# A change to a kernel

A Trainium2 kernel in raw Bass. Each change is traced through the code before it is run; then its result is given, and at the end why.

## The inputs

From the reference program:

~~~python
D_MODEL = 1024
BATCH = 1
SEQ = 512
DEPTH = 1
MIX_WIDTH = D_MODEL
CONV_WIDTH = MIX_WIDTH // 2
CONV_GROUPS = 8
CONV_K = 3
MLSTM_HEADS = 4
MLSTM_V_DIM = (MIX_WIDTH - CONV_WIDTH) // MLSTM_HEADS
MLSTM_QK_DIM = MLSTM_V_DIM // 2
CHUNK = 128
D_FF = 2816
FFN_RESIDUAL_SCALE = 0.5
EPS = 1e-6
NEG_INF = -1e30
IN_SIZES = (CONV_WIDTH, CONV_WIDTH, CONV_WIDTH,
            MLSTM_HEADS * MLSTM_QK_DIM, MLSTM_HEADS * MLSTM_QK_DIM,
            MLSTM_HEADS * MLSTM_V_DIM, MLSTM_HEADS * MLSTM_V_DIM,
            2 * MLSTM_HEADS, 2 * MLSTM_HEADS)
W_IN_COLS = sum(IN_SIZES)
N_HEADS = 16
HEAD_DIM = D_MODEL // N_HEADS
D_ATTN = N_HEADS * HEAD_DIM
BLOCK_Q = 128
SB_SCALE = HEAD_DIM ** -0.5
POOL_WINDOWS = (2, 4, 8, 16)
N_POOL_GROUPS = len(POOL_WINDOWS)
D_POOL = D_MODEL
POOL_GROUP_DIM = D_POOL // N_POOL_GROUPS
SPLITS = (D_ATTN, D_ATTN, D_ATTN, D_ATTN, D_POOL, D_POOL, D_MODEL, D_MODEL)
IN_COLS = sum(SPLITS)
_drawn_inputs = setup_inputs
def setup_inputs(seed=0):
    out = dict(first_inputs(seed))
    for name, value in second_inputs(seed + 1).items():
        if name != "x":
            out[name + "_2"] = value
    return out
def setup_inputs(seed=0):
    import zlib
    import numpy as np
    out = dict(_drawn_inputs(seed))
    spreads = {}
    factors = {'conv_b': 4.475,
     'gate_i_bias': 8.0,
     'mlstm_norm': 3.189,
     'norm_ffn2_post': 3.614,
     'norm_gain_2': 8.0,
     'b_ada_2': 8.0,
     'pool_scale_2': 8.0}
    for name, (base, spread) in spreads.items():
        noise = np.random.default_rng([zlib.crc32(name.encode()), seed]).standard_normal(out[name].shape)
        drawn = base * np.exp(spread * noise) if base else spread * noise
        out[name] = __import__('jax').numpy.asarray(drawn.astype(out[name].dtype))
    for name, factor in factors.items():
        out[name] = (out[name] * factor).astype(out[name].dtype)
    return out
~~~

## The kernel

This version passes the check below. Parts that the changes do not touch are left out, as marked.

~~~python
import concourse.bass as bass
from concourse import mybir
from contextlib import ExitStack
fp32 = mybir.dt.float32
f32r = mybir.dt.float32r
bf16 = mybir.dt.bfloat16
ALU = mybir.AluOpType
ACT = mybir.ActivationFunctionType
AX = mybir.AxisListType
P = 128
T = 512
TB = T // P
D = 1024
KD = D // P
FF = 2816
KF = FF // P
SLOT = 2048
CB = SLOT // KD
EPS = 1e-6
NEG = -1e30
ORDER = [7, 6, 5, 4, 2, 3, 0, 1]
PAIR = [6, 4, 2, 0]
COLS = slice(0, T // 2), slice(T // 2, T)
HEADS = 4
DK = 64
DV = 128
CONV = 512
QO, KO, VO, OO, GO = 3 * CONV, 3 * CONV + 256, 3 * CONV + 512, 3 * CONV + 1024, 3 * CONV + 1536
PAIRS = 8
# ... lines 30 to 36 stand in the diff
PRODS = 7
S_F1I = 0
S_F1O = S_F1I + 2 * PLAIN[0]
S_MIX = S_F1O + NFO
S_MO = S_MIX + 12
S_F2I = S_MO + 4
S_F2O = S_F2I + 2 * PLAIN[1]
# ... lines 44 to 88 left out
ADA = 3 * D // 4
BANK1, BANK2, BANK5 = (0, 1), 4, 5
# ... lines 91 to 99 left out
ATT_DVE = {0: [("Q", 0, 0), ("sum", 1), ("gate",), ("Q", 0, 1), ("lo", 0, 0), ("V",)], 1: [("Q", 0, 2)],
# ... lines 101 to 104 left out
class Chain:
# ... lines 106 to 112 left out
    def link(self, instruction):
        self.n += 1
        at = self.base + self.n
        if self.i is not None:
            at = self.i * self.per + at
        instruction.then_inc(self.sem, 1)
        self.engine.wait_ge(self.sem, at)
def program(nc, a, out):
    with ExitStack() as ctx:
# ... lines 122 to 126 left out
        xT = sb("xT", [P, KD, T])
        ah = sb("ah", [P, KD, T], f32r)
        al = sb("al", [P, KD, T], f32r)
# ... lines 130 to 132 left out
        sq = sb("sq", [P, 2, T])
        rstd = sb("rstd", [P, T])
        r4 = sb("r4", [P, TB])
        acc = sb("acc", [P, T])
# ... lines 137 to 139 left out
        ones = sb("ones", [P, P])
# ... lines 141 to 145 left out
        par = sb("par", [P, P])
        gbias = sb("gbias", [P, 1])
        gw = sb("gw", [P, KD, 16])
        sc = sb("sc", [P, KD])
# ... lines 150 to 157 left out
        with ExitStack() as phase:
            hid = sb("hid", [P, KF, T], where=phase)
# ... lines 160 to 168 left out
            sh = sb("sh", [P, 3, KD // 2, T // 2], f32r, where=phase)
            sl = sb("sl", [P, 3, KD // 2, T // 2], f32r, where=phase)
# ... lines 171 to 257 left out
        ps = ctx.enter_context(nc.psum_tensor("ps", [P, 8, T], fp32))
        raw_full = [sem(f"raw_full{i}") for i in range(2)]
        hi_done, lo_done, hi_front = sem("hi_done"), sem("lo_done"), sem("hi_front")
        raw_first, hi_first, lo_first = sem("raw_first"), sem("hi_first"), sem("lo_first")
        slot_used = sem("slot_used")
        x_in, par_in = [sem(f"x_in{b}") for b in range(TB)], sem("par_in")
        gates_in = sem("gates_in")
        const_done, par_cols, par_ready = sem("const_done"), sem("par_cols"), sem("par_ready")
        ident_done, gain_in, gain_ready, par_mm = sem("ident_done"), sem("gain_in"), sem("gain_ready"), sem("par_mm")
        xt_mm = sem("xt_mm")
        x_ready = sem("x_ready")
        x_act = sem("x_act")
        x_odd = sem("x_odd")
        sq_done, acc_step, sum_done = sem("sq_done"), sem("acc_step"), sem("sum_done")
        var_done, rstd_done, rb_done = sem("var_done"), sem("rstd_done"), sem("rb_done")
        bank_done = sem("bank_done")
        gt_done = sem("gt_done")
        t_done, ah_done, a_ready = sem("t_done"), sem("ah_done"), sem("a_ready")
        silu_done, hid_ready = sem("silu_done"), sem("hid_ready")
        raw_block = {name: sem(f"raw_{name}") for name in ("B11", "B12", "B21", "B22")}
        t_sum, p_hi, p_lo, p_used = sem("t_sum"), sem("p_hi"), sem("p_lo"), sem("p_used")
        xg_done, s_sum, s_hi, s_ready = sem("xg_done"), sem("s_sum"), sem("s_hi"), sem("s_ready")
# ... lines 280 to 286 left out
        sc_done, ada_step, ada_mm, mod_done = sem("sc_done"), sem("ada_step"), sem("ada_mm"), sem("mod_done")
# ... lines 288 to 308 left out
        ga_used, branch_read, out_front = sem("ga_used"), sem("branch_read"), sem("out_front")
# ... lines 310 to 314 left out
        col, n_par = {}, 0
# ... lines 316 to 347 left out
        X_DVE = 4
# ... lines 349 to 352 left out
        NORM = {0: 0, 1: 1, 2: 3, 3: 4, 4: 6, 5: 7, 6: 8, 7: 9}
# ... lines 354 to 418 left out
        def moving_of(f, name):
            low, high = slice(0, KD // 2), slice(KD // 2, KD)
# ... lines 421 to 429 left out
        def _(sp):
# ... lines 431 to 434 left out
            def load(n, source):
                w = raw[n % 2][:, :].rearrange("p (k c) -> p k c", k=source.shape[1])
                sp.dma_start(w, source).then_inc(raw_full[n % 2], 16)
# ... lines 438 to 441 left out
            def ffn(base_in, w_in, base_out, w_out):
                if base_in:
                    sp.wait_ge(lo_done, base_in - 1)
                    load(base_in, w_in[:, :, 0:CB])
                else:
                    w = raw[0][:, :].rearrange("p (k c) -> p k c", k=KD)
                    sp.dma_start(w[:, KD // 2:KD, :], w_in[:, KD // 2:KD, 0:CB]).then_inc(raw_first, 16)
                    sp.dma_start(w[:, 0:KD // 2, :], w_in[:, 0:KD // 2, 0:CB]).then_inc(raw_full[0], 16)
                    for b in range(2, TB):
                        x_block(b)
                if base_in:
# ... lines 453 to 464 stand in the diff
                def pair_blocks(i):
                    n = SEVEN_AT[f] - 1
                    gate = sp.snap(i * CB + PLAIN[f] * CB)
                    up = sp.snap(i * CB + (PLAIN[f] * CB + FF))
                    sp.wait_ge(p_lo, i * PRODS + (PRODS * n + 2))
                    block("B11", bass.ds(up, CB))
                    sp.wait_ge(t_sum, i * 4 + (4 * n + 3))
                    block("B12", bass.ds(gate, CB))
# ... lines 473 to 477 left out
                sp.wait_ge(lo_done, base_out - 1)
                block("B12", slice(c0, c0 + CB))
                block("B22", slice(c0, c0 + CB))
                sp.wait_ge(lo_done, base_out)
# ... lines 482 to 490 left out
                with sp.Fori(1, NFO // 2) as i:
                    chunk = [sp.snap(i * 4), sp.snap(i * 4 + 2)]
                    for j in range(2):
                        sp.wait_ge(lo_done, i * 2 + (base_out + j - 1))
                        load(base_out + j, w_out[:, bass.ds(chunk[j], 2), :])
                sp.wait_ge(lo_done, base_out + NFO - 2)
                load(base_out + NFO - 1, w_out[:, 2 * (NFO - 1):2 * NFO, :])
            ffn(S_F1I, W1I, S_F1O, W1O)
            for j, (p, kind, _) in enumerate(MIXER):
                n = S_MIX + j
                sp.wait_ge(lo_done, n - 1)
# ... lines 502 to 506 left out
            for j in range(4):
                sp.wait_ge(lo_done, S_MO + j - 1)
                load(S_MO + j, WMO[:, 2 * MIX_OUT[j]:2 * MIX_OUT[j] + 2, :])
            ffn(S_F2I, W2I, S_F2O, W2O)
            with sp.Fori(0, PAIRS) as p:
                at = [sp.snap(p * P + m * D) for m in range(4)]
                for j in range(2):
                    sp.wait_ge(lo_done, p * 2 + (S_ATT + j - 1))
# ... lines 515 to 649 left out
        def _(act):
# ... lines 651 to 655 left out
            def hi(n, i=0):
                step = landed[n] - landed[n - 2] if n >= 2 else 16
                act.wait_ge(raw_full[n % 2], i * step + landed[n])
                if n >= 2:
                    act.wait_ge(slot_used, i * 2 + (n - 1))
                nc.scalar.activation(wh[n % 2][:], raw[n % 2][:], ACT.Copy).then_inc(hi_done, 2 if n + 1 in AHEAD else 1)
# ... lines 662 to 664 left out
            def squares(stage, ready, banks=False):
                for j, k in enumerate(ORDER):
                    ready(j, k)
                    if stage == 6:
                        target = sq6(j)
                    elif j >= 2:
                        act.wait_ge(acc_step, ACC[stage] + max(1, j - 2))
                    elif stage:
                        act.wait_ge(*((acc_step, ACC[stage]) if j == 0 else (sum_done, NORM[stage])))
                    if stage != 6:
                        target = sq[:, j % 2, :]
                    source = xT[:, k, :] if not banks else ps[:, k, :] if k < 7 else h7[:]
                    nc.scalar.activation(target, source, ACT.Square).then_inc(sq_done, 1)
                    if stage == 5 and j == 1:
                        nc.scalar.activation(h6, ps[:, 6, :], ACT.Copy).then_inc(h6_done, 1)
            def root(stage, h=None):
                act.wait_ge(var_done, NORM[stage] + (h or 0) + 1)
                part = r4[:] if h is None else r4[:, 2 * h:2 * h + 2]
                nc.scalar.activation(part, part, ACT.Sqrt).then_inc(rstd_done, 1)
            def load_root(n):
                nc.scalar.activation(scrap[:, n:n + 1], zero1[:], ACT.Sqrt)
# ... lines 686 to 704 left out
            def carry_over(stage, last, gain, x_stage, pre_gain):
# ... lines 706 to 724 left out
                def high(h, q):
                    act.wait_ge(*((x_ready, XB[x_stage] + h + 1) if q == 0 else (x_odd, XO[x_stage] + 3 * h + q)))
                    for k in ORDER[2 * q:2 * q + 2]:
                        nc.scalar.activation(ah[:, k, COLS[h]], xT[:, k, COLS[h]], ACT.Copy, scale=pcol(pre_gain, k)).then_inc(ah_done, 1)
# ... lines 729 to 764 left out
            def gained_x(f, k):
                nc.scalar.activation(xg(f, k), xT[:, k, :], ACT.Copy, scale=pcol(("norm_ffn1_pre", "norm_ffn2_pre")[f], k)).then_inc(xg_done, 1)
            def ffn(f, stage, base_in, base_out, first):
                def unit(j, i=0):
                    act.wait_ge(hid_ready, i * 2 + (f * NFO + j + 1))
                    if j >= 2:
                        act.wait_ge(slot_used, i * 2 + (base_out + j - 1))
                    else:
                        act.wait_ge(p_used, PRODS * last + 3)
                    nc.scalar.activation(rh(j), hid[:, bass.ds(i * 4 + 2 * j, 2), :], ACT.Copy).then_inc(rhi_done, 1)
                first_pair = SEVEN_AT[f]
                last = first_pair + SEVEN[f] - 1
                def plain(i):
                    initial = isinstance(i, int) and i == 0
                    if initial and f:
                        act.wait_ge(slot_used, base_in)
                        hi_ahead(base_in + 3)
                        hi(base_in + 2)
                        for k in range(4):
# ... lines 784 to 793 stand in the diff
                    name = PRODUCTS[k]
                    if name in T_SUMS:
                        act.wait_ge(t_sum, i * 8 + (4 * n + T_SUMS[name]))
                    else:
                        act.wait_ge(raw_block[name], i * 32 + 16 * (n + 1))
                    nc.scalar.activation(ring_of(wh, f, k), weight_of(f, name), ACT.Copy).then_inc(p_hi, 1)
                def moving_sum(target, source):
                    act.wait_ge(s_sum, 4 * f + {"S1": 1, "S3": 2, "S2": 3, "S4": 4}[source])
                    at = {"S1": (1, 1), "S3": (1, 0), "S2": (0, 0), "S4": (0, 1)}[source]
                    nc.scalar.activation(target, xg_quarter(f, *at), ACT.Copy).then_inc(s_hi, 1)
                def pair(i, par, begin=False, end=False):
# ... lines 805 to 809 left out
                    def gate(h):
                        act.wait_ge(gate_ready, i * 4 + (2 * n + h + 1))
                        nc.scalar.activation(hid[:, bass.ds(i * 4 + 2 * (PLAIN[f] + par), 2), COLS[h]], (gate1, gate2)[h][:], ACT.Silu).then_inc(gate_silu, 1)
                    half = slice(0, SLOT // 2), slice(SLOT // 2, SLOT)
                    def out_half(k):
                        tile, at = base_out % 2, half[k]
                        act.wait_ge(raw_full[tile], landed[base_out])
                        nc.scalar.activation(wh[tile][:, at], raw[tile][:, at], ACT.Copy).then_inc(hi_done if k else hi_front, 1)
                    if begin:
                        act.wait_ge(slot_used, base_out)
# ... lines 820 to 822 left out
                    high(2, i, n)
                    high(3, i, n)
                    used(1)
                    if not begin:
                        act.wait_ge(half_done, i * 2 + n)
                    elif f:
                        act.wait_ge(half_done, n)
                    product(up1, BANK1[par % 2])
                    high(4, i, n)
# ... lines 832 to 840 stand in the diff
                    gate(0)
                    used(5)
                    if end:
                        out_half(0)
                    else:
                        high(0, i, n + 1)
                    gate(1)
                    used(6)
                    if end:
# ... lines 850 to 863 stand in the diff
                    pair(i, 0)
                    pair(i, 1)
                if SEVEN[f] % 2 == 0:
# ... lines 867 to 869 left out
                hi(base_out + 1)
                with act.Fori(0, 4) as i:
# ... lines 872 to 894 left out
                x_copy(0, q)
            for j in range(4, KD):
                turned_hi(1, j)
# ... lines 898 to 917 stand in the diff
                act.wait_ge(gates_in, 16 * 5)
                for q in range(4):
                    last = nc.scalar.activation(gh[:, :, 32 * q:32 * q + HEADS], gw[:, :, HEADS * q:HEADS * q + HEADS], ACT.Copy)
                last.then_inc(gw_hi, 1)
            ffn(0, 0, S_F1I, S_F1O, gates_hi)
            carry_over(1, S_MIX - 1, "norm_ffn1_post", 1, "norm_mix_pre")
# ... lines 924 to 927 left out
            def mixer_step(kind, *step):
# ... lines 929 to 948 left out
                elif kind == "prep":
# ... lines 950 to 954 left out
                    act.wait_ge(wk_free, WORK[("cols",)])
# ... lines 956 to 1132 left out
            def moving_sum(target, source, n):
                act.wait_ge(s_sum, 8 + n)
                nc.scalar.activation(target, source, ACT.Copy).then_inc(s_hi, 1)
# ... lines 1136 to 1269 left out
        def _(dve):
            chain = Chain(dve, dve_self)
            def lo(n, i=0):
                dve.wait_ge(hi_done, i * 2 + (n + 1))
                nc.vector.tensor_tensor(wl[n % 2][:], raw[n % 2][:], wh[n % 2][:].bitcast(fp32), ALU.subtract).then_inc(lo_done, 2 if n + 1 in AHEAD else 1)
            def lo_ahead(n):
                dve.wait_ge(ahead_hi, AHEAD[n])
                high, low = weights(n)
                nc.vector.tensor_tensor(low[:], raw[n % 2][:], high[:].bitcast(fp32), ALU.subtract)
            def inverse(stage, bank):
                dve.wait_ge(sum_done, NORM[stage] + 1)
                if stage in (0, 4):
                    chain.link(nc.vector.tensor_scalar(v4[:], ps[:, bank, 0:T:P], 1.0 / D, EPS, ALU.mult, ALU.add))
                    nc.vector.reciprocal(r4[:], v4[:]).then_inc(var_done, 1)
                    chain.link(nc.vector.tensor_scalar(v4[:], v4[:], EPS, None, ALU.mult))
                    return
                if stage == 5:
                    chain.link(nc.vector.scalar_tensor_tensor(r4[:], ps[:, bank, 0:T:P], 1.0 / D, v4[:], ALU.mult, ALU.add))
                else:
                    chain.link(nc.vector.tensor_scalar(r4[:], ps[:, bank, 0:T:P], 1.0 / D, EPS, ALU.mult, ALU.add))
                nc.vector.reciprocal(r4[:], r4[:]).then_inc(var_done, 1)
# ... lines 1291 to 1328 left out
            def carry_over(stage, last, gain, x_stage, pre, pre_gain, early):
# ... lines 1330 to 1335 left out
                def normed(h, q):
# ... lines 1337 to 1342 left out
                    spread = ps[:, (7, 5)[h], COLS[0]] if q == 0 else rstd[:, COLS[h]]
# ... lines 1344 to 1354 left out
                def low(h, q):
                    for j in (2 * q, 2 * q + 1):
                        k = ORDER[j]
                        dve.wait_ge(ah_done, READY[pre] + 8 * h + j + 1)
                        nc.vector.scalar_tensor_tensor(al[:, k, COLS[h]], xT[:, k, COLS[h]], pcol(pre_gain, k), ah[:, k, COLS[h]].bitcast(fp32),
                                                       ALU.mult, ALU.subtract).then_inc(a_ready, 1)
# ... lines 1361 to 1402 left out
            def add_squares(stage):
                for j in range(1, 7):
                    dve.wait_ge(sq_done, 8 * stage + j + 1)
                    dve.wait_ge(*((sum_done, NORM[stage]) if j == 1 else (acc_step, ACC[stage] + j - 1)))
                    nc.vector.tensor_tensor(acc[:], sq[:, 0, :] if j == 1 else acc[:], sq[:, j % 2, :], ALU.add).then_inc(acc_step, 1)
            def post_norm(stage, o, last, gain, x_stage):
                add_squares(stage)
                variance(stage, 7)
                def scaled(j):
                    if j >= 4:
                        dve.wait_ge(*((x_ready, XB[x_stage] + j // 2 - 1) if j % 2 == 0 else (x_odd, XO[x_stage] + j // 2 - 1)))
# ... lines 1414 to 1417 left out
                def added(j):
# ... lines 1419 to 1422 left out
                    nc.vector.tensor_tensor(xT[:, k, :], t_of(j), xT[:, k, :], ALU.add).then_inc(x_odd if j % 2 else x_ready, 1)
# ... lines 1424 to 1430 left out
            def ffn(f, stage, base_in, base_out, first):
                r2 = rstd[:].unsqueeze(1).to_broadcast([P, 2, T])
                r_half = [rstd[:, COLS[h]].unsqueeze(1).to_broadcast([P, 2, T // 2]) for h in range(2)]
                def unit(j, i=0):
                    dve.wait_ge(rhi_done, i * 2 + ((R_F1, R_F2)[f] + j + 1))
                    nc.vector.tensor_tensor(rl(j), hid[:, bass.ds(i * 4 + 2 * j, 2), :], rh(j).bitcast(fp32), ALU.subtract).then_inc(rlo_done, 1)
                first_pair = SEVEN_AT[f]
                last = first_pair + SEVEN[f] - 1
                def scaled_gate(i):
                    dve.wait_ge(slot_used, i * 2 + (base_in + 1))
                    bank = 6 if isinstance(i, int) and i == 0 else 0
                    nc.vector.tensor_tensor(gt, ps[:, bank:bank + 2, :], r2, ALU.mult).then_inc(gt_done, 1)
                def plain_hidden(i):
# ... lines 1444 to 1460 stand in the diff
                    nc.vector.tensor_tensor(ring_of(wl, f, k), weight_of(f, PRODUCTS[k]), ring_of(wh, f, k).bitcast(fp32), ALU.subtract).then_inc(p_lo, 1)
                def weight_sum(name, i, n, before=True):
                    if name == "T3" or before:
                        dve.wait_ge(p_lo, i * 2 * PRODS + (PRODS * n + {"T1": -2, "T2": -4, "T3": 2, "T4": 0}[name]))
                    for block in {"T1": ("B11", "B12"), "T2": ("B22",), "T3": (), "T4": ("B21",)}[name]:
                        dve.wait_ge(raw_block[block], i * 32 + 16 * (n + 1))
                    if name == "T4" or name == "T2":
                        dve.wait_ge(t_sum, i * 8 + (4 * n + (1 if name == "T2" else 2)))
                    target, left, right = {"T1": (t1, raw_of(f, "B12"), raw_of(f, "B11")), "T2": (t2, raw_of(f, "B22"), t1),
                                           "T3": (t1, raw_of(f, "B22"), raw_of(f, "B12")), "T4": (t4[:], raw_of(f, "B21"), t2)}[name]
                    nc.vector.tensor_tensor(target, left, right, ALU.subtract).then_inc(t_sum, 1)
                def moving_low(low, high, source, n):
                    dve.wait_ge(s_hi, 4 * f + n)
                    nc.vector.tensor_tensor(low, source, high.bitcast(fp32), ALU.subtract).then_inc(s_ready, 1)
                def hidden(i, par, h):
# ... lines 1476 to 1481 left out
                    else:
# ... lines 1483 to 1485 left out
                        nc.vector.tensor_tensor(at, ps[:, BANK1[par % 2], :].rearrange("p (c t) -> p c t", c=2), at, ALU.mult).then_inc(hid_ready, 1)
                def out_half(k):
                    tile, at = base_out % 2, slice(k * SLOT // 2, (k + 1) * SLOT // 2)
                    dve.wait_ge(*((hi_done, base_out + 1) if k else (hi_front, f + 1)))
                    part = nc.vector.tensor_tensor(wl[tile][:, at], raw[tile][:, at], wh[tile][:, at].bitcast(fp32), ALU.subtract)
                    if k:
                        part.then_inc(lo_done, 1)
                def pair(i, par, begin=False, end=False):
                    n = first_pair + par
                    def used(k):
                        dve.wait_ge(p_used, i * 2 * PRODS + (PRODS * n + k))
                    def join(tile, bank):
                        nc.vector.tensor_tensor(tile[:], ps[:, bank, :].rearrange("p (c t) -> p c t", c=2), tile[:], ALU.add).then_inc(joined, 1)
                    def scaled(tile, h):
# ... lines 1500 to 1506 stand in the diff
                        hidden(i, par - 1, 0)
                        low(2, i, n)
                        hidden(i, par - 1, 1)
# ... lines 1510 to 1519 stand in the diff
                    dve.wait_ge(copied, i * 6 + (3 * n + 3))
                    join(gate1, BANK5)
                    if not end:
                        weight_sum("T2", i, n + 1)
# ... lines 1524 to 1527 left out
                    join(gate2, BANK1[par % 2])
                    if not end:
                        low(0, i, n + 1)
                    scaled(gate2, 1)
                    if end:
                        out_half(0)
                    used(6)
# ... lines 1535 to 1564 stand in the diff
                with dve.Fori(1, (SEVEN[f] - 1) // 2) as i:
                    pair(i, 0)
                    pair(i, 1)
                if SEVEN[f] % 2 == 0:
                    pair(SEVEN[f] // 2 - 1, 0)
                pair((SEVEN[f] - 1) // 2, (SEVEN[f] - 1) % 2, end=True)
                lo(base_out + 1)
                def modulation(i, b):
                    cols = ada[:, bass.ds(i * ADA, ADA)]
# ... lines 1574 to 1585 left out
                if f:
                    dve.wait_ge(sc_done, 1)
# ... lines 1588 to 1604 left out
            dve.wait_ge(par_mm, 1)
            nc.vector.tensor_copy(par[:, 0:KD], ps[:, 7, 0:KD]).then_inc(gain_ready, 1)
# ... lines 1607 to 1615 left out
            first_lo(OTHER, hi_done, lo_done)
            for j in range(4, KD):
                turned_lo(0, j)
            for q in (0, 1):
                x_copy(0, q)
            for j in range(KD):
                turned_lo(1, j)
# ... lines 1623 to 1641 stand in the diff
                    cols = slice(32 * q, 32 * q + HEADS)
                    last = nc.vector.tensor_tensor(gl[:, :, cols], gw[:, :, HEADS * q:HEADS * q + HEADS],
                                                   gh[:, :, cols].bitcast(fp32), ALU.subtract)
                last.then_inc(gw_lo, 1)
# ... lines 1646 to 1648 left out
            def modulated():
# ... lines 1650 to 1652 left out
                nc.vector.tensor_tensor(gmod[:], gmod[:], par[:, col["norm_gain_2"]:col["norm_gain_2"] + 8], ALU.mult).then_inc(mod_done, 1)
# ... lines 1654 to 1656 left out
            def mixer_step(kind, *step):
                if kind == "spread":
                    inverse(2, 5)
                    dve.wait_ge(rb_done, NORM[2] + 1)
                    chain.link(nc.vector.tensor_copy(rstd[:], ps[:, 5, :]))
                    chain.link(nc.vector.tensor_tensor(rsq, rstd[:], rstd[:], ALU.mult))
                elif kind == "rows" and step[0] == 0:
                    dve.wait_ge(gate_mm, 1)
                    nc.vector.tensor_tensor(zrow, ps[:, 4, :], rstd[:], ALU.mult).then_inc(zr_done, 1)
# ... lines 1666 to 1760 left out
            for n, (p, what, during) in enumerate(MIXER):
# ... lines 1762 to 1768 left out
                sums, r2 = ps[:, b:b + 2, :], rstd[:].unsqueeze(1).to_broadcast([P, 2, T])
# ... lines 1770 to 1900 left out
            def att_round(r):
                ends = isinstance(r, int) and r in (0, PAIRS - 1)
                for s in range(16):
                    steps = ATT_DVE.get(s, [])
                    if ends and r == PAIRS - 1 and s == 15:
                        steps = steps[::-1]
# ... lines 1907 to 1974 left out
            low, high = slice(0, KD // 2), slice(KD // 2, KD)
            def whole_quarter(target, rows, h):
                chain.link(nc.vector.tensor_tensor(target, ah[:, rows, COLS[h]].bitcast(fp32), al[:, rows, COLS[h]].bitcast(fp32), ALU.add))
            def moving_sum(target, left, right, op, n):
                nc.vector.tensor_tensor(target, left, right, op).then_inc(s_sum, 1)
                dve.wait_ge(s_sum, 8 + n)
            def moving_low(target, source, top, n):
                dve.wait_ge(s_hi, 8 + n)
                nc.vector.tensor_tensor(target, source, top.bitcast(fp32), ALU.subtract).then_inc(s_ready, 1)
# ... lines 1984 to 2116 left out
        def _(pe):
# ... lines 2118 to 2121 left out
            def in_slot(n, i, banks, moving, steps=None, ready=None, free=None, used=None):
                for j, k in enumerate(ORDER):
                    if steps:
                        steps(j)
                    if j == 0:
                        if free:
                            free()
                        pe.wait_ge(lo_done, i * 2 + (n + 1))
                    if ready is not None:
                        pe.wait_ge(a_ready, READY[ready] + j + 1)
                    for c in range(2):
                        at = slice(k * CB + c * P, k * CB + (c + 1) * P)
                        last = three(ps[:, banks + c, :], (wh[n % 2][:, at], wl[n % 2][:, at]),
                                     (moving[0][:, k, :], moving[1][:, k, :]), j == 0, j == KD - 1)
                    if used and j < KD - 1:
                        last.then_inc(used, 1)
                last.then_inc(slot_used, 1)
# ... lines 2139 to 2165 left out
            def last_halves(n, moving, ready, o, stage):
                pe.wait_ge(lo_done, n + 1)
                pe.wait_ge(rlo_done, ready)
                for h in range(2):
                    for j, c in enumerate(ORDER):
# ... lines 2171 to 2176 left out
                        end.then_inc(bank_done if 8 * h + j < 15 else slot_used, 1)
# ... lines 2178 to 2182 left out
            def half_sums(stage, bank, h):
                o = HALVED[stage]
                for step in range(2):
                    if step == 0:
                        pe.wait_ge(acc_step, ACC[stage] + 2 * h + 2)
                    else:
                        pe.wait_ge(sq_done, 8 * stage + 4 * h + 4)
# ... lines 2190 to 2193 left out
                last.then_inc(sum_done, 1)
            def next_sums(o, bank):
# ... lines 2196 to 2200 left out
                last.then_inc(sum_done, 1)
            def half_spread(stage, bank, h):
                pe.wait_ge(rstd_done, NORM[stage] + h + 1)
                for b in range(2):
                    last = nc.tensor.transpose(ps[:, bank, b * P:(b + 1) * P], r4[:, 2 * h + b:2 * h + b + 1].to_broadcast([P, P]), ident[:])
                last.then_inc(rb_done, 1)
            def half_slot(n, h, j, banks):
                k = ORDER[j]
                high, low = weights(n)
                for c in range(2):
                    at = slice(k * CB + c * P, k * CB + (c + 1) * P)
                    last = three(ps[:, banks + c, COLS[h]], (high[:, at], low[:, at]),
                                 (ah[:, k, COLS[h]], al[:, k, COLS[h]]), j == 0, j == KD - 1)
                if h == 1 and j == KD - 1:
                    last.then_inc(slot_used, 1)
            def keep_busy(bank, n):
# ... lines 2217 to 2222 stand in the diff
                        pe.wait_ge(acc_step, ACC[stage] + 6)
                    else:
                        pe.wait_ge(sq_done, 8 * stage + 8)
                    source = acc[:] if step == 0 else sq[:, 1, :]
                    for b in range(TB):
                        last = nc.tensor.matmul(ps[:, bank, b * P:(b + 1) * P], source[:, b * P:(b + 1) * P], ones[:],
                                                start=step == 0 and b == 0, stop=step == 1 and b == TB - 1)
                last.then_inc(sum_done, 1)
            def spread(stage, bank):
                pe.wait_ge(rstd_done, NORM[stage] + 1)
                for b in range(TB):
                    last = nc.tensor.transpose(ps[:, bank, b * P:(b + 1) * P], r4[:, b:b + 1].to_broadcast([P, P]), ident[:])
                last.then_inc(rb_done, 1)
            def modulation_sums(part):
                for j in range(4 * part, 4 * part + 4):
# ... lines 2238 to 2244 stand in the diff
                    if name in S_READY:
                        pe.wait_ge(s_ready, 4 * f + (4 if f == 2 else S_READY[name]))
                    if name in ("T2", "B22", "T3"):
                        pe.wait_ge(copied, i * 6 + (3 * n + ("T2", "B22", "T3").index(name) + 1))
# ... lines 2249 to 2255 stand in the diff
                        for kk in range(KD // 2):
                            for part in range(2):
                                nc.tensor.matmul(ps[:, bank, COLS[nb]], ring_of(wh, f, k)[:, kk, nb * P:(nb + 1) * P], (high, low)[part][:, kk, :],
                                                 start=name in OPENS and nb == 0 and kk == 0 and part == 0, stop=False, skip_group_check=True)
                    pe.wait_ge(p_lo, i * 2 * PRODS + (PRODS * n + k + 1))
                    for nb in range(2):
                        for kk in range(KD // 2):
# ... lines 2263 to 2268 stand in the diff
                        for j in range(KD):
                            if h == 0 and j in (0, 4):
                                pe.wait_ge((lo_first, lo_done)[j // 4], 1)
                            pe.wait_ge(a_ready, KD * h + j + 1)
                            half_slot(base_in, h, j, 6)
                            if h == 0 and j == 3:
                                turn_x(1, range(4))
# ... lines 2276 to 2298 stand in the diff
                    pe.wait_ge(lo_done, base_in + 2)
                    for j in range(KD):
                        pe.wait_ge(a_ready, READY[pre] + j + 1)
                        half_slot(base_in, 0, j, 6)
# ... lines 2303 to 2305 left out
                        if j % 2:
                            if j == 1:
                                pe.wait_ge(ev_done, 8 * 1 + 7)
                                pe.wait_ge(hid_ready, PLAIN[0])
# ... lines 2310 to 2321 left out
                    def sums_and_spread(j):
                        if j == 0:
                            pe.wait_ge(acc_step, ACC[4] + 2)
                            next_sums(1, 4)
                        elif j == 2:
                            spread(stage, 4)
                    in_slot(base_in + 2, 0, 0, (ah, al), steps=sums_and_spread)
                    pe.wait_ge(hid_ready, NFO + 1)
# ... lines 2330 to 2339 stand in the diff
                if SEVEN[f] % 2:
                    products(f, SEVEN[f] // 2, 0)
                def unit(j, i=0, **more):
                    out_slot(base_out + j, i, (rh(j), rl(j)), i * 2 + ((R_F1, R_F2)[f] + j + 1), **more)
                def free(c):
                    if c == 2:
                        pe.wait_ge(hid_ready, f * NFO + PLAIN[f])
# ... lines 2347 to 2350 left out
                    elif c == BANK1[1 - SEVEN[f] % 2]:
                        pe.wait_ge(hid_ready, (f + 1) * NFO)
# ... lines 2353 to 2379 left out
            nc.tensor.transpose(ps[:, 7, 0:KD], par_rows[0:KD, :], ident[0:KD, 0:KD]).then_inc(par_mm, 1)
# ... lines 2381 to 2466 left out
            for n, (p, what, during) in list(enumerate(MIXER))[2:]:
                if n >= 3:
                    pe.wait_ge(*evacuated[MIXER[n - 2][:2]])
                def steps(k):
# ... lines 2471 to 2532 left out
            def steps_of(j, r):
                def steps(k):
# ... lines 2535 to 2578 left out
            for j in range(8):
# ... lines 2580 to 2585 left out
                def turned(tile):
                    pe.wait_ge(ybl_done, tile + 1)
# ... lines 2588 to 2678 left out
~~~

## The check

Each version is built for the chip and then run in the instruction-level simulator with its race detector on. The run must end, and the outputs must be finite and agree with the reference within bounds. A version can fail by a data race, a semaphore race, a deadlock, NaN or inf, wrong values, a read of memory that it has not written, or a refusal by the build. The simulator fills memory that was never written with NaN and refuses most reads of bytes that still belong to an earlier tile. The race detector takes semaphore waits and drains, with what follows from them, as order. Queue order serves between TensorE's matmuls and transposes, except in the row-tile case below; on another engine it does not order a compute instruction's write after an earlier compute instruction's read, whatever the distance. It also counts as data races, when nothing orders them, two engines on one PSUM bank and 32-partition quadrant, reads included; two matmuls from different row tiles of one tiling mode into one bank and quadrant; and two Pool instructions in which different Q7 cores both read or both write the same 16 partitions, the cores being counted from each operand's start partition. A wait on an engine's compute instruction covers its earlier compute instructions. Most reads of SBUF or PSUM bytes last written under another tensor's name are refused, padding included.

## Change 1, to the kernel above

~~~diff
--- before.py
+++ after.py
@@ -30,7 +30,7 @@
 WINDOWS = (2, 4, 8, 16)
 ZSCALE = 0.125
 NFO = KF // 2
-PLAIN = (2, 2)
+PLAIN = (1, 2)
 SEVEN = tuple(NFO - n for n in PLAIN)
 GATED = 4
 PLAIN_AT, SEVEN_AT = (0, PLAIN[0]), (0, SEVEN[0], SEVEN[0] + SEVEN[1])
@@ -453,12 +453,10 @@
                     sp.wait_ge(lo_done, base_in)
                 load(base_in + 1, w_in[:, :, FF:FF + CB])
                 f = 1 if base_in else 0
-                with sp.Fori(1, PLAIN[f]) as i:
-                    gate, up = sp.snap(i * CB), sp.snap(i * CB + FF)
-                    sp.wait_ge(lo_done, i * 2 + (base_in - 1))
-                    load(base_in, w_in[:, :, bass.ds(gate, CB)])
-                    sp.wait_ge(lo_done, i * 2 + base_in)
-                    load(base_in + 1, w_in[:, :, bass.ds(up, CB)])
+                for i in range(1, PLAIN[f]):
+                    for j in range(2):
+                        sp.wait_ge(lo_done, 2 * i + (base_in + j - 1))
+                        load(base_in + 2 * i + j, w_in[:, :, i * CB + j * FF:(i + 1) * CB + j * FF])
                 def block(name, at):
                     row = (int(name[1]) - 1) * (KD // 2)
                     sp.dma_start(raw_of(f, name), w_in[:, row:row + KD // 2, at]).then_inc(raw_block[name], 16)
@@ -784,10 +782,13 @@
                             gained_x(f, k)
                     if initial:
                         root(stage)
-                        if not f:
-                            hi(base_in + 3)
-                        for k in range(4 if f else 3, KD):
+                        for k in range(4, KD):
                             gained_x(f, k)
+                    plain_silu(i)
+                def condition_silu():
+                    act.wait_ge(par_ready, 1)
+                    nc.scalar.activation(sc[:], par[:, col["c_2"]:col["c_2"] + KD], ACT.Silu).then_inc(sc_done, 1)
+                def plain_silu(i):
                     act.wait_ge(gt_done, i + (PLAIN_AT[f] + 1))
                     nc.scalar.activation(sg, gt, ACT.Silu).then_inc(silu_done, 1)
                 def high(k, i, n):
@@ -832,9 +833,14 @@
                     used(2)
                     product(gate2, BANK5)
                     high(5, i, n)
+                    if begin and not f:
+                        root(stage)
                     used(3)
                     product(gate1, BANK1[par % 2])
                     high(6, i, n)
+                    if begin and not f:
+                        plain_silu(0)
+                        condition_silu()
                     if end:
                         unit(0)
                         unit(1)
@@ -850,14 +856,36 @@
                         out_half(1)
                     else:
                         high(1, i, n + 1)
-                plain(0)
-                moving_sum(sh[:, 0, :, :], "S1")
-                moving_sum(sh[:, 2, :, :], "S4")
-                moving_sum(sh[:, 1, :, :], "S3")
-                plain(PLAIN[f] - 1)
-                act.wait_ge(slot_used, base_out - 1)
-                high(0, 0, first_pair)
-                high(1, 0, first_pair)
+                def first_square(j):
+                    nc.scalar.activation(hid[:, 2 + j, :], xT[:, ORDER[j], :], ACT.Square).then_inc(sq_done, 1)
+                if f:
+                    plain(0)
+                    moving_sum(sh[:, 0, :, :], "S1")
+                    moving_sum(sh[:, 2, :, :], "S4")
+                    moving_sum(sh[:, 1, :, :], "S3")
+                    plain(PLAIN[f] - 1)
+                    act.wait_ge(slot_used, base_out - 1)
+                    high(0, 0, first_pair)
+                    high(1, 0, first_pair)
+                else:
+                    act.wait_ge(x_act, 4)
+                    act.wait_ge(x_ready, 2)
+                    for k in range(KD // 2, KD):
+                        gained_x(f, k)
+                    act.wait_ge(x_ready, X_DVE)
+                    for k in range(KD // 2):
+                        gained_x(f, k)
+                    moving_sum(sh[:, 0, :, :], "S1")
+                    act.wait_ge(slot_used, base_out - 1)
+                    high(0, 0, first_pair)
+                    for j in range(KD // 2):
+                        first_square(j)
+                    high(1, 0, first_pair)
+                    for j in range(KD // 2, KD):
+                        first_square(j)
+                    load_root(3)
+                    moving_sum(sh[:, 2, :, :], "S4")
+                    moving_sum(sh[:, 1, :, :], "S3")
                 pair(0, 0, begin=True)
                 pair(0, 1)
                 with act.Fori(1, (SEVEN[f] - 1) // 2) as i:
@@ -898,20 +926,6 @@
             hi(1)
             for q in (0, 1):
                 x_copy(1, q)
-            def turned(j, k):
-                if j == 0:
-                    act.wait_ge(x_act, 4)
-                    act.wait_ge(x_ready, 2)
-                elif j == 2:
-                    hi(2)
-                elif j == 4:
-                    act.wait_ge(x_ready, X_DVE)
-            squares(0, turned)
-            act.wait_ge(par_ready, 1)
-            for k in range(3):
-                gained_x(0, k)
-            nc.scalar.activation(sc[:], par[:, col["c_2"]:col["c_2"] + KD], ACT.Silu).then_inc(sc_done, 1)
-            load_root(3)
             def gates_hi():
                 load_root(0)
                 act.wait_ge(gpad, 1)
@@ -1444,17 +1458,15 @@
                     dve.wait_ge(silu_done, i + (PLAIN_AT[f] + 1))
                     dve.wait_ge(slot_used, i * 2 + (base_in + 2))
                     nc.vector.tensor_tensor(hid[:, bass.ds(i * 2, 2), :], sg, ps[:, 2:4, :], ALU.mult).then_inc(hid_ready, 1)
+                def root_rows(bank):
+                    dve.wait_ge(rb_done, NORM[stage] + 1)
+                    chain.link(nc.vector.tensor_copy(rstd[:], ps[:, bank, :]))
+                    scaled_gate(0)
                 def plain():
-                    if f:
-                        lo_ahead(base_in + 3)
-                        lo(base_in + 2)
-                        inverse(stage, 4)
-                    else:
-                        inverse(stage, 4)
-                        lo(base_in + 3)
-                    dve.wait_ge(rb_done, NORM[stage] + 1)
-                    chain.link(nc.vector.tensor_copy(rstd[:], ps[:, 4, :]))
-                    scaled_gate(0)
+                    lo_ahead(base_in + 3)
+                    lo(base_in + 2)
+                    inverse(stage, 4)
+                    root_rows(4)
                     plain_hidden(0)
                 def low(k, i, n):
                     dve.wait_ge(p_hi, i * 2 * PRODS + (PRODS * n + k + 1))
@@ -1500,7 +1512,8 @@
                         dve.wait_ge(joined, i * 6 + (3 * n + h + 1))
                         nc.vector.tensor_tensor(tile[:], tile[:], r_half[h], ALU.mult).then_inc(gate_ready, 1)
                     if begin:
-                        plain_hidden(PLAIN[f] - 1)
+                        if f:
+                            plain_hidden(PLAIN[f] - 1)
                         moving_low(al[:, 0:KD // 2, COLS[1]], ah[:, 0:KD // 2, COLS[1]], xg_quarter(f, 0, 0), 4)
                         low(2, i, n)
                     else:
@@ -1510,10 +1523,14 @@
                     weight_sum("T4", i, n, before=f > 0 or not begin)
                     low(3, i, n)
                     low(4, i, n)
+                    if begin and not f:
+                        inverse(stage, BANK1[1])
                     low(5, i, n)
                     if not end:
                         weight_sum("T1", i, n + 1)
                     low(6, i, n)
+                    if begin and not f:
+                        root_rows(BANK1[1])
                     if end:
                         unit(0)
                     used(4)
@@ -1535,30 +1552,53 @@
                     join(up1, BANK2)
                     if not end:
                         low(1, i, n + 1)
+                        if begin and not f:
+                            plain_hidden(0)
                         weight_sum("T3", i, n + 1)
                     else:
                         out_half(1)
                         hidden(i, par, 0)
                         hidden(i, par, 1)
-                plain()
                 x11, x12, x21, x22 = (xg_quarter(f, *at) for at in ((0, 0), (0, 1), (1, 0), (1, 1)))
-                dve.wait_ge(xg_done, KD * (f + 1))
+                def first_squares():
+                    for n in range(1, 4):
+                        dve.wait_ge(sq_done, 2 * n + 2)
+                        if n > 1:
+                            dve.wait_ge(acc_step, 2 * n - 2)
+                        nc.vector.tensor_tensor(hid[:, 2:4, :], hid[:, 2:4, :], hid[:, 2 * n + 2:2 * n + 4, :], ALU.add).then_inc(acc_step, 2)
+                if f:
+                    plain()
+                    dve.wait_ge(xg_done, KD * (f + 1))
+                else:
+                    dve.wait_ge(xg_done, KD // 2)
                 nc.vector.tensor_tensor(x22, x21, x22, ALU.add).then_inc(s_sum, 1)
+                if not f:
+                    dve.wait_ge(xg_done, KD)
                 nc.vector.tensor_tensor(x21, x11, x21, ALU.subtract).then_inc(s_sum, 1)
                 dve.wait_ge(s_sum, 4 * f + 1)
                 nc.vector.tensor_tensor(x11, x22, x11, ALU.subtract).then_inc(s_sum, 1)
                 if f:
                     dve.wait_ge(x_odd, XO[2] + 6)
                 weight_sum("T1", 0, first_pair, before=f > 0)
+                if not f:
+                    moving_low(sl[:, 0, :, :], sh[:, 0, :, :], x22, 1)
+                    low(0, 0, first_pair)
                 dve.wait_ge(s_sum, 4 * f + 3)
                 nc.vector.tensor_tensor(x12, x12, x11, ALU.subtract).then_inc(s_sum, 1)
-                weight_sum("T2", 0, first_pair, before=f > 0)
-                moving_low(sl[:, 0, :, :], sh[:, 0, :, :], x22, 1)
-                scaled_gate(PLAIN[f] - 1)
+                if f:
+                    weight_sum("T2", 0, first_pair)
+                    moving_low(sl[:, 0, :, :], sh[:, 0, :, :], x22, 1)
+                    scaled_gate(PLAIN[f] - 1)
+                else:
+                    low(1, 0, first_pair)
+                    weight_sum("T2", 0, first_pair, before=False)
+                    vectors_read()
+                    first_squares()
                 moving_low(sl[:, 2, :, :], sh[:, 2, :, :], x12, 2)
                 moving_low(sl[:, 1, :, :], sh[:, 1, :, :], x21, 3)
-                low(0, 0, first_pair)
-                low(1, 0, first_pair)
+                if f:
+                    low(0, 0, first_pair)
+                    low(1, 0, first_pair)
                 weight_sum("T3", 0, first_pair)
                 pair(0, 0, begin=True)
                 pair(0, 1)
@@ -1623,19 +1663,13 @@
             lo(1)
             for q in (2, 3):
                 x_copy(1, q)
-            for j in range(1, 7):
-                if j == 2:
-                    lo(2)
-                dve.wait_ge(sq_done, j + 1)
-                if j > 1:
-                    dve.wait_ge(acc_step, j - 1)
-                nc.vector.tensor_tensor(acc[:], sq[:, 0, :] if j == 1 else acc[:], sq[:, j % 2, :], ALU.add).then_inc(acc_step, 1)
-            dve.wait_ge(par_mm, 2)
-            chain.link(nc.vector.tensor_copy(par[:, KD:n_par], ps[:, 5, KD:n_par]))
-            for name in ("norm_ffn1_post", "norm_ffn2_post"):
-                cols = par[:, col[name]:col[name] + KD]
-                last = nc.vector.tensor_scalar(cols, cols, 0.5, None, ALU.mult)
-            last.then_inc(par_ready, 1)
+            def vectors_read():
+                dve.wait_ge(par_mm, 2)
+                chain.link(nc.vector.tensor_copy(par[:, KD:n_par], ps[:, 5, KD:n_par]))
+                for name in ("norm_ffn1_post", "norm_ffn2_post"):
+                    cols = par[:, col[name]:col[name] + KD]
+                    last = nc.vector.tensor_scalar(cols, cols, 0.5, None, ALU.mult)
+                last.then_inc(par_ready, 1)
             def gates_lo():
                 dve.wait_ge(gw_hi, 1)
                 for q in range(4):
@@ -2217,6 +2251,13 @@
                 for _ in range(n):
                     nc.tensor.matmul(ps[:, bank, :].rearrange("p (b t) -> p b t", t=P), identb[:],
                                      identb[:].unsqueeze(1).to_broadcast([P, TB, P]), start=True, stop=True)
+            def first_sums(bank):
+                pe.wait_ge(acc_step, 6)
+                for b in range(TB):
+                    for c in range(2):
+                        last = nc.tensor.matmul(ps[:, bank, b * P:(b + 1) * P], hid[:, 2 + c, b * P:(b + 1) * P], ones[:],
+                                                start=b == 0 and c == 0, stop=b == TB - 1 and c == 1)
+                last.then_inc(sum_done, 1)
             def sums(stage, bank):
                 for step in range(2):
                     if step == 0:
@@ -2238,7 +2279,7 @@
                     last = nc.tensor.matmul(ps[:, 6, j:j + P], ada[:, j * P:(j + 1) * P], ones[:], start=True, stop=True)
                 if part == 5:
                     last.then_inc(ada_mm, 1)
-            def products(f, i, par, begin=False):
+            def products(f, i, par, begin=False, ahead={}, behind={}):
                 n = SEVEN_AT[f] + par
                 for k, name in enumerate(PRODUCTS):
                     bank = {"T1": BANK5, "B22": BANK5, "B21": BANK2}.get(name, BANK1[par])
@@ -2249,7 +2290,9 @@
                     elif name == "T4":
                         pe.wait_ge(joined, i * 6 + (3 * n + 2))
                     elif name == "B11" and begin:
-                        pe.wait_ge(*((branch_read, 7) if f == 2 else (gt_done, PLAIN_AT[f] + PLAIN[f])))
+                        pe.wait_ge(*((branch_read, 7) if f == 2 else (gt_done, PLAIN_AT[f] + PLAIN[f]) if f else (x_ready, X_DVE)))
+                    if k in ahead:
+                        ahead[k]()
                     pe.wait_ge(p_hi, i * 2 * PRODS + (PRODS * n + k + 1))
                     high, low = moving_of(f, name)
                     for nb in range(2):
@@ -2263,6 +2306,8 @@
                             last = nc.tensor.matmul(ps[:, bank, COLS[nb]], ring_of(wl, f, k)[:, kk, nb * P:(nb + 1) * P], high[:, kk, :],
                                                     start=False, stop=kk == KD // 2 - 1, skip_group_check=True)
                     last.then_inc(p_used, 1)
+                    if k in behind:
+                        behind[k]()
             def ffn(f, pre, stage, base_in, base_out, o):
                 def first_pairs():
                     for h in range(2):
@@ -2276,23 +2321,14 @@
                             elif h == 0 and j == KD - 1:
                                 pe.wait_ge(x_ready, 2)
                                 turn_x(1, range(4, KD))
-                    def vectors_and_sums(j):
+                    def vectors_turned(j):
                         if j == 0:
                             pe.wait_ge(x_act, 2)
                         elif j == 4:
                             pe.wait_ge(x_act, 4)
                             pe.wait_ge(par_in, 16 * (len(vectors) - 1))
                             nc.tensor.transpose(ps[:, 5, 0:n_par], par_rows[0:n_par, :], ident[0:n_par, 0:n_par]).then_inc(par_mm, 1)
-                        elif j == 7:
-                            sums(stage, 4)
-                    in_slot(base_in + 1, 0, 2, (ah, al), steps=vectors_and_sums)
-                    def spread_here(j):
-                        if j == 2:
-                            spread(stage, 4)
-                    pe.wait_ge(x_ready, X_DVE)
-                    in_slot(base_in + 2, 0, 0, (ah, al), steps=spread_here)
-                    pe.wait_ge(hid_ready, 1)
-                    in_slot(base_in + 3, 0, 2, (ah, al))
+                    in_slot(base_in + 1, 0, 2, (ah, al), steps=vectors_turned)
                 def pair_halves():
                     pe.wait_ge(rs_done, 2 * 1 + 1)
                     pe.wait_ge(ev_done, 8 * 1 + 5)
@@ -2330,10 +2366,13 @@
                     in_slot(base_in + 3, 0, 2, (ah, al))
                 if f:
                     pair_halves()
+                    products(f, 0, 0, begin=True)
+                    products(f, 0, 1)
                 else:
                     first_pairs()
-                products(f, 0, 0, begin=True)
-                products(f, 0, 1)
+                    products(f, 0, 0, begin=True, ahead={1: lambda: pe.wait_ge(par_ready, 1)},
+                             behind={1: lambda: first_sums(BANK1[1]), 2: lambda: spread(stage, BANK1[1])})
+                    products(f, 0, 1, ahead={0: lambda: pe.wait_ge(gt_done, 1)})
                 with pe.Fori(1, SEVEN[f] // 2) as i:
                     products(f, i, 0)
                     products(f, i, 1)
~~~

### Trace

1. The hunks, in order.
 - `PLAIN = (1, 2)`: SEVEN (10, 9), SEVEN_AT (0, 10, 19), PLAIN_AT (0, 1), S_F1O 2, S_MIX 13, S_MO 25, S_F2I 29, S_F2O 33.
 - SP: the Fori over plain loads becomes a Python loop on `raw` and `lo_done`.
 - ACT `plain`: `hi(base_in + 3)` goes; `plain_silu` and `condition_silu` are split off.
 - ACT `pair`: `root`, `plain_silu(0)` and `condition_silu` enter the first pair.
 - ACT before `pair`: squares go into `hid[:, 2:10]`; gains, S1, high(0) and high(1) are reordered.
 - ACT: the old `squares(0, turned)` block goes.
 - DVE: `root_rows`, `inverse` on bank 1, late `plain_hidden(0)`, `first_squares`, early low(0) and low(1), and `vectors_read` as a function.
 - PE: `first_sums`, hooks `ahead` and `behind`, two slots fewer, bank 1 instead of 4.

2. SP loads. With f=0, `range(1, 1)` is empty: slots 0 and 1 only. With f=1, i=1, j=0 waits for lo_done 30 (base_in+1) and loads slot 31; j=1 waits for 31 (base_in+2) and loads slot 32. The old Fori at i=1 waited for base_in+1 and base_in+2. Columns are `CB:2*CB` and `CB+FF:2*CB+FF`, as before. Tile parity is kept, because the slot numbers after f=0 shift by 2.

3. Pair counts. For f=0, DVE runs pairs 0 and 1, Fori i=1..3 (six more), then `pair(4, 0)` and `pair(4, 1, end=True)`: ten. PE runs 0, 1 and i=1..4: ten, with no odd tail. ACT's Fori has the same bound as DVE's. Gate columns of `hid` start at 2*(1+par) and reach 2*(1+1)+16 = 20, so 20:22 is last; KF is 22. For f=1 there are nine with the tail `pair(4, 0)`. p_used starts from 7*10 = 70 on all engines, since all use SEVEN_AT.

4. Removed hi and lo. hi(2), hi(3) and lo(2), lo(3) go together with their two `in_slot` calls and SP loads. `out_half` now waits for hi_done base_out+1 = 3: slots 0, 1 and 2 give 3. slot_used reaches 2 before the pairs, which is what `act.wait_ge(slot_used, base_out)` asks. The `landed` table is left out, so its derivation from PLAIN is not visible.

5. Does gained_x read `xT` or `par` too early? ACT waits for x_act 4 and x_ready 2 before k=4..7, then for X_DVE=4 before k=0..3. The removed squares used the same thresholds for ORDER's first four (7, 6, 5, 4) and for the rest. The gain columns `par[:, 0:KD]` come with gain_ready, not par_ready; ACT's wait for it stands in lines left out. `vectors_read` writes only `par[:, KD:n_par]`, disjoint from these.

6. Moving sums. DVE waits for xg_done 4, which is k=4..7, exactly x21 and x22, and makes x22. It waits for 8 before using x11. s_sum 1, 2, 3 follow, then 4 after `wait_ge(s_sum, 3)`. ACT's S1 needs 1, S4 needs 4, S3 needs 2. DVE's low halves take s_hi 1, 2, 3, in ACT's order S1, S4, S3.

7. Squares in `hid`. ACT increments sq_done eight times, at hid 2..9. DVE n=1 waits for 4 and adds 4:6 to 2:4; n=2 waits for 6 and acc_step 2, adding 6:8; n=3 waits for 8 and acc_step 4, adding 8:10. acc_step ends at 6, as the old six single steps did, so ACC of later stages holds. `first_sums` waits for 6 and sums both rows; start on b=0, c=0 clears the bank's bits, later blocks overwrite and then add, as the Trainium skill's PSUM page states for has_written. Its columns 0:T:P are those that `inverse` reads.

8. Is `hid[:, 2:4]` overwritten while PE reads it? The first writer is ACT's gate(0). ACT has passed `root`, whose var_done follows DVE's wait for sum_done, and sum_done covers PE's reads. The later blocks 4:10 are written after that as well. Plain's result goes to hid 0:2, disjoint.

9. Banks. BANK1=(0, 1), BANK2=4, BANK5=5. Pair 0 uses 0, 4, 5; sums and spread use 1; plain results wait in 6:8 and 2:4. Spread overwrites bank 1 after rstd_done, which follows var_done and so DVE's read of bank 1. Pair 1's B11 rewrites bank 1 after `gt_done >= 1`; the copy to rstd is chained before it. B11 of pair 0 waits for x_ready 4, on top of the x_act 4 that PE met earlier, which releases the turning banks. Bank 5 holds the vectors until T1, held by `pe.wait_ge(par_ready, 1)`. Banks 2:4 are next written by out slots, whose free(2) waits for hid_ready 1, which is plain_hidden.

10. Is there a cycle? The waits give B11 at k=0, T1 at 1, T2 at 2, B22, T3 and so on.
 - ACT: S1, high(0), four squares, high(1) (t_sum 1), four squares, S4, S3, high(2), high(3), used(1), high(4), used(2), high(5), root, used(3), high(6), plain_silu.
 - DVE: T1 sum, the S1 low, low(0), low(1), T2, vectors_read, first_squares, the S4 and S3 lows, T3, the S2 low, low(2), T4, low(3), low(4), inverse, low(5), T1 next, low(6), root_rows.
 - PE: B11, par_ready, T1, first_sums, T2, spread.
 Inverse needs first_sums, which needs acc_step 6, par_ready and p_lo 2, all earlier on DVE. low(5) needs ACT past used(2), which is T1. low(6) needs root (var_done, issued) and used(3), PE's T2, which needs copied 1 and p_lo 3. root_rows needs spread, which needs root. plain_silu needs gt_done. No wait points forward.

11. Next blocks. DVE's T1 for pair 1 needs B11 and B12: SP at i=1, n=-1 waits for p_lo 2 and t_sum 3, both reached before pair(0,0). p_lo 5 for T1 is low(4), already issued. T3 of pair 0 waits for p_lo 2, which low(1) now gives.

12. Ring reuse. high(0) follows slot_used 1 and high(2) follows slot_used 2; formerly 3 and 4, for the last users of wh[0] and wh[1]. The last users are now slots 0 and 1. S2 overwrites part of `ah` and its low half part of `al`; `act.wait_ge(slot_used, base_out)` = 2 covers PE's reads of both, DVE's through s_hi 4.

13. plain_hidden(0) at the end of pair 0: silu_done 1, slot_used 2, then hid_ready 1. Pair 0's own `hidden` comes in pair 1, so hid_ready keeps its order. Could `gt` or `sg`, now alive during pair 0, share bytes with a live weight tile? Their definitions, like those of xg and the ring's last tiles, are left out. In f=1 sg is alive beside t1, t2, gate2 and up1, which fits separate places; the rest is open.

14. Python names: `stage`, `vectors_read`, `condition_silu` and `load_root` are all bound before they are used. Operands are fp32 SBUF views or one PSUM input, legal for their engines. SBUF does not grow.

15. Weighing. Counts, bank hand-overs and engine order all close. The riskiest new access is `first_sums` and spread in bank 1 amid pair 0; `ahead={0: lambda: pe.wait_ge(gt_done, 1)}` closes it. What remains is unseen aliasing of gt, sg and xg, where a data race would be the likeliest failure. The forecast is a pass.

Verdict before the run: it passes the check (chance of passing: 75 in 100).

### Result

The version read memory that it had not written, or went out of bounds.

~~~text
RuntimeError: Attempt to read data for sbuf tensor hid (id: 40) accessed memory that's partially uninitialized
~~~

## Trying a fix

The message says that a read of `hid` met bytes never written; it names no instruction. `B21` and `B22` take rows from `KD // 2` on, so in a product of tokens by `B` the second digit of x11 to x22 is the k half and the first the token half. The first sum, `x22 = x21 + x22`, therefore reads all eight k of the second token half. The change lets it start at `xg_done` 4, when ACT has written only k 4 to 7; `x21`, k 0 to 3, may still be unwritten. The xg views likely lie in `hid`, their definition being left out. Step 6 equates k 4 to 7 with x21 and x22 wrongly. The repair must supply all eight gains before the first sum. Every other sum comes after that.

~~~diff
--- before.py
+++ after.py
@@ -1571,8 +1571,6 @@
                     dve.wait_ge(xg_done, KD * (f + 1))
                 else:
-                    dve.wait_ge(xg_done, KD // 2)
+                    dve.wait_ge(xg_done, KD)
                 nc.vector.tensor_tensor(x22, x21, x22, ALU.add).then_inc(s_sum, 1)
-                if not f:
-                    dve.wait_ge(xg_done, KD)
                 nc.vector.tensor_tensor(x21, x11, x21, ALU.subtract).then_inc(s_sum, 1)
                 dve.wait_ge(s_sum, 4 * f + 1)
~~~

With `xg_done` at 8 before the first sum, both k halves of each token half are written. ACT issues all eight gains before it waits for `s_sum` 1, and DVE has finished its `x_copy` calls earlier, so the longer wait closes no cycle and changes no count. The risk is a second fault that the first one hid: the squares in `hid[:, 2:10]` may share chunks with xg, or `gt` and `sg` with a live tile. Those definitions are left out, so a pass is only somewhat likely. Chance of passing: 69 in 100.

The patched version passed the check.

The run confirms that waiting for all eight gains before the first sum clears the fault, and that the squares in `hid` and the late `gt` and `sg` pass the check; the patched version was not run on a chip. The patch cures the fault. It gives up only the start of that sum beside ACT's last four gains. That xg lies in `hid` rests on a left-out definition, as the try says with "likely".

## Why change 1 failed

The deciding rule is in the Trainium skill's architecture overview: engines run in parallel and synchronise only through semaphores. Before the change, `dve.wait_ge(xg_done, KD * (f + 1))` stood ahead of this add for both values of f. A chip would be harmed too: DVE could add leftover or half-written bytes, and S1 and the sums built on it would be wrong (not run).

The trace in hindsight. Step 6 took the first index of `xg_quarter` for the K half without checking. Its definition is left out, but the printed weight rows fix the meaning. The old wait ahead of this very add pointed the same way.

"It waits for 8 before using x11" is true, but comes one instruction too late for x21. Step 15's "Counts, bank hand-overs and engine order all close" fails with it. The aliasing of gt, sg and xg that it held open is not a fault that any run showed; the patched version keeps those uses and passes.

To carry over. When a change lowers a semaphore threshold so that a consumer starts after part of the producer's loop, derive from the index convention which slices each operand spans, and check that every one is among the writes counted so far.
